# One-hot gate matmuls in peer_gates: half of each token group moved to float32r high/low pairs, with low-part ratios computed in advance

A Trainium2 kernel in raw Bass, reviewed for correctness before it was run.

## The reference

~~~python
import math
import jax, jax.numpy as jnp
from jax import lax
import numpy as np
D_MODEL = 1024
BATCH = 1
SEQ = 1024
DEPTH = 1
DEC_BATCH = 8
DEC_SEQ = 4
PAST_LEN = 8192
PAGE_SIZE = 128
GLA_WIDTH = D_MODEL // 2
S5_WIDTH = D_MODEL - GLA_WIDTH
GLA_HEADS = 4
GLA_DV = GLA_WIDTH // GLA_HEADS
GLA_DK = GLA_DV // 2
GLA_RANK = 16
GLA_TAU = 16.0
GLA_CHUNK = 64
S5_GROUP_CH = 16
S5_GROUPS = S5_WIDTH // S5_GROUP_CH
S5_STATE = 64
PEER_KEYS = 128
PEER_EXPERTS = PEER_KEYS * PEER_KEYS
PEER_HEADS = 8
PEER_DQ = 256
PEER_TOPK = 16
PEER_BLOCK = 128
EPS = 1e-6
SPLIT_SIZES = (GLA_HEADS * GLA_DK, GLA_HEADS * GLA_DK, GLA_WIDTH, GLA_WIDTH, GLA_RANK, S5_WIDTH)
IN_COLS = sum(SPLIT_SIZES)
SPLIT_POINTS = tuple(int(v) for v in np.cumsum(SPLIT_SIZES)[:-1])
kernel_name = 'hymba_gla_s5_peer_step'
def rmsnorm(x, gain):
    xf = x.astype(jnp.float32)
    y = xf * lax.rsqrt(jnp.mean(xf * xf, axis=-1, keepdims=True) + EPS)
    return (y * gain.astype(jnp.float32)).astype(x.dtype)
def gla_mixer(q, k, v, log_a, s0):
    f32 = jnp.float32
    B, L, H, _ = q.shape
    C = math.gcd(L, GLA_CHUNK)
    n = L // C
    def to_chunks(t):
        return t.astype(f32).reshape(B, n, C, H, t.shape[-1]).transpose(1, 0, 3, 2, 4)
    qc, kc, vc, ac = map(to_chunks, (q * (GLA_DK ** -0.5), k, v, log_a))
    causal = jnp.tril(jnp.ones((C, C), dtype=bool))[:, :, None]
    def step(S, inp):
        qb, kb, vb, ab = inp
        b = jnp.cumsum(ab, axis=2)
        o_inter = jnp.einsum('bhcd,bhde->bhce', qb * jnp.exp(b), S)
        diff = b[:, :, :, None, :] - b[:, :, None, :, :]
        decay = jnp.exp(jnp.where(causal, diff, -jnp.inf))
        scores = jnp.einsum('bhid,bhijd,bhjd->bhij', qb, decay, kb)
        o = o_inter + jnp.einsum('bhij,bhje->bhie', scores, vb)
        b_last = b[:, :, -1:, :]
        S_new = jnp.exp(b_last[:, :, 0, :])[..., None] * S + jnp.einsum(
            'bhcd,bhce->bhde', kb * jnp.exp(b_last - b), vb)
        return S_new, o
    S_fin, o = lax.scan(step, s0.astype(f32), (qc, kc, vc, ac))
    o = o.transpose(1, 0, 3, 2, 4).reshape(B, L, H, vc.shape[-1])
    return o, S_fin
def s5_mixer(u, s_re, s_im, lam_re, lam_im, log_dt, b_re, b_im, c_re, c_im, d_skip):
    f32 = jnp.float32
    Bsz, L, _ = u.shape
    ug = u.astype(f32).reshape(Bsz, L, S5_GROUPS, S5_GROUP_CH)
    dt = jnp.exp(log_dt.astype(f32))[:, None]
    lr, li = lam_re.astype(f32), lam_im.astype(f32)
    mag = jnp.exp(lr * dt)
    ab_re, ab_im = mag * jnp.cos(li * dt), mag * jnp.sin(li * dt)
    den = lr * lr + li * li
    nr, ni = ab_re - 1.0, ab_im
    f_re = (nr * lr + ni * li) / den
    f_im = (ni * lr - nr * li) / den
    br, bi = b_re.astype(f32), b_im.astype(f32)
    bb_re = f_re[..., None] * br - f_im[..., None] * bi
    bb_im = f_re[..., None] * bi + f_im[..., None] * br
    bu_re = jnp.einsum('blgc,gpc->blgp', ug, bb_re)
    bu_im = jnp.einsum('blgc,gpc->blgp', ug, bb_im)
    sr, si = s_re.astype(f32), s_im.astype(f32)
    bu_re = bu_re.at[:, 0].add(ab_re * sr - ab_im * si)
    bu_im = bu_im.at[:, 0].add(ab_re * si + ab_im * sr)
    a_re = jnp.broadcast_to(ab_re, bu_re.shape)
    a_im = jnp.broadcast_to(ab_im, bu_im.shape)
    def combine(e1, e2):
        a1r, a1i, b1r, b1i = e1
        a2r, a2i, b2r, b2i = e2
        return (a1r * a2r - a1i * a2i,
                a1r * a2i + a1i * a2r,
                a2r * b1r - a2i * b1i + b2r,
                a2r * b1i + a2i * b1r + b2i)
    _, _, h_re, h_im = lax.associative_scan(combine, (a_re, a_im, bu_re, bu_im), axis=1)
    y = (jnp.einsum('blgp,gcp->blgc', h_re, c_re.astype(f32))
         - jnp.einsum('blgp,gcp->blgc', h_im, c_im.astype(f32)))
    y = y + d_skip.astype(f32).reshape(S5_GROUPS, S5_GROUP_CH) * ug
    return y.reshape(Bsz, L, S5_WIDTH), h_re[:, -1], h_im[:, -1]
def peer_ffn(h, w_query, sub_keys, expert_u, expert_v):
    f32 = jnp.float32
    Bsz, L, D = h.shape
    T = Bsz * L
    ht = h.reshape(T, D)
    q = (ht @ w_query).reshape(T, PEER_HEADS, 2, PEER_DQ // 2)
    s = jnp.einsum('thpd,hpnd->thpn', q, sub_keys).astype(f32)
    top_s, top_i = lax.top_k(s, PEER_TOPK)
    cand_s = top_s[:, :, 0, :, None] + top_s[:, :, 1, None, :]
    cand_i = top_i[:, :, 0, :, None] * PEER_KEYS + top_i[:, :, 1, None, :]
    cand_s = cand_s.reshape(T, PEER_HEADS, PEER_TOPK * PEER_TOPK)
    cand_i = cand_i.reshape(T, PEER_HEADS, PEER_TOPK * PEER_TOPK)
    fin_s, pos = lax.top_k(cand_s, PEER_TOPK)
    fin_i = jnp.take_along_axis(cand_i, pos, axis=-1)
    gate = jax.nn.softmax(fin_s, axis=-1)
    idx = fin_i.reshape(T, PEER_HEADS * PEER_TOPK)
    gate = gate.reshape(T, PEER_HEADS * PEER_TOPK).astype(h.dtype)
    pad = (-T) % PEER_BLOCK
    nb = (T + pad) // PEER_BLOCK
    xb = jnp.pad(ht, ((0, pad), (0, 0))).reshape(nb, PEER_BLOCK, D)
    ib = jnp.pad(idx, ((0, pad), (0, 0))).reshape(nb, PEER_BLOCK, -1)
    gb = jnp.pad(gate, ((0, pad), (0, 0))).reshape(nb, PEER_BLOCK, -1)
    def block(args):
        xk, ik, gk = args
        act = jax.nn.gelu(jnp.einsum('tkd,td->tk', expert_u[ik], xk))
        return jnp.einsum('tk,tkd->td', gk * act, expert_v[ik])
    out = lax.map(block, (xb, ib, gb))
    return out.reshape(nb * PEER_BLOCK, D)[:T].reshape(Bsz, L, D)
def decoder_layer(x, s_gla, s_re, s_im, norm1, w_in, w_a2, b_a2, gla_norm,
                  lam_re, lam_im, log_dt, b_re, b_im, c_re, c_im, d_skip,
                  w_glu, b_glu, w_out, norm2, peer_wq, peer_keys, peer_u, peer_v):
    Bsz, L, _ = x.shape
    h = rmsnorm(x, norm1)
    proj = h @ w_in
    q, k, v, g, a_lr, u = jnp.split(proj, SPLIT_POINTS, axis=-1)
    log_a = jax.nn.log_sigmoid((a_lr @ w_a2 + b_a2).astype(jnp.float32)) / GLA_TAU
    q = q.reshape(Bsz, L, GLA_HEADS, GLA_DK)
    k = k.reshape(Bsz, L, GLA_HEADS, GLA_DK)
    v = v.reshape(Bsz, L, GLA_HEADS, GLA_DV)
    log_a = log_a.reshape(Bsz, L, GLA_HEADS, GLA_DK)
    o_gla, s_gla_new = gla_mixer(q, k, v, log_a, s_gla)
    o_gla = rmsnorm(o_gla.astype(x.dtype), gla_norm).reshape(Bsz, L, GLA_WIDTH) * jax.nn.silu(g)
    y_s5, sre_new, sim_new = s5_mixer(u, s_re, s_im, lam_re, lam_im, log_dt,
                                      b_re, b_im, c_re, c_im, d_skip)
    z = jax.nn.gelu(y_s5.astype(x.dtype))
    o_s5 = z * jax.nn.sigmoid(z @ w_glu + b_glu)
    x = x + jnp.concatenate([o_gla, o_s5], axis=-1) @ w_out
    x = x + peer_ffn(rmsnorm(x, norm2), peer_wq, peer_keys, peer_u, peer_v)
    return (x, s_gla_new.astype(s_gla.dtype), sre_new.astype(s_re.dtype), sim_new.astype(s_im.dtype))
def setup_inputs(seed: int = 0) -> dict:
    key = jax.random.key(seed)
    ks = iter(jax.random.split(key, 40))
    f32 = jnp.float32
    def nrm(shape, scale):
        return scale * jax.random.normal(next(ks), shape, f32)
    Ld = DEPTH
    n_idx = jnp.arange(S5_STATE, dtype=f32)
    return {
        'x_prompt': nrm((BATCH, SEQ, D_MODEL), 1.0),
        'x_sample': nrm((DEC_BATCH, DEC_SEQ, D_MODEL), 1.0),
        'state_gla': nrm((Ld, DEC_BATCH, GLA_HEADS, GLA_DK, GLA_DV), 4.0),
        'state_s5_re': nrm((Ld, DEC_BATCH, S5_GROUPS, S5_STATE), 1.0),
        'state_s5_im': nrm((Ld, DEC_BATCH, S5_GROUPS, S5_STATE), 1.0),
        'norm1': 1.0 + nrm((Ld, D_MODEL), 0.02),
        'w_in': nrm((Ld, D_MODEL, IN_COLS), D_MODEL ** -0.5),
        'w_a2': nrm((Ld, GLA_RANK, GLA_HEADS * GLA_DK), GLA_RANK ** -0.5),
        'b_a2': 2.0 + nrm((Ld, GLA_HEADS * GLA_DK), 0.1),
        'gla_norm': 1.0 + nrm((Ld, GLA_HEADS, GLA_DV), 0.02),
        's5_lam_re': -0.5 + nrm((Ld, S5_GROUPS, S5_STATE), 0.01),
        's5_lam_im': math.pi * n_idx + nrm((Ld, S5_GROUPS, S5_STATE), 0.01),
        's5_log_dt': jax.random.uniform(next(ks), (Ld, S5_GROUPS), f32, math.log(1e-3), math.log(1e-1)),
        's5_b_re': nrm((Ld, S5_GROUPS, S5_STATE, S5_GROUP_CH), (2 * S5_GROUP_CH) ** -0.5),
        's5_b_im': nrm((Ld, S5_GROUPS, S5_STATE, S5_GROUP_CH), (2 * S5_GROUP_CH) ** -0.5),
        's5_c_re': nrm((Ld, S5_GROUPS, S5_GROUP_CH, S5_STATE), (2 * S5_STATE) ** -0.5),
        's5_c_im': nrm((Ld, S5_GROUPS, S5_GROUP_CH, S5_STATE), (2 * S5_STATE) ** -0.5),
        's5_d': nrm((Ld, S5_WIDTH), 1.0),
        'w_glu': nrm((Ld, S5_WIDTH, S5_WIDTH), S5_WIDTH ** -0.5),
        'b_glu': nrm((Ld, S5_WIDTH), 0.02),
        'w_out': nrm((Ld, D_MODEL, D_MODEL), D_MODEL ** -0.5),
        'norm2': 1.0 + nrm((Ld, D_MODEL), 0.02),
        'peer_wq': nrm((Ld, D_MODEL, PEER_HEADS * PEER_DQ), D_MODEL ** -0.5),
        'peer_keys': nrm((Ld, PEER_HEADS, 2, PEER_KEYS, PEER_DQ // 2), (PEER_DQ // 2) ** -0.5),
        'peer_u': nrm((Ld, PEER_EXPERTS, D_MODEL), D_MODEL ** -0.5),
        'peer_v': nrm((Ld, PEER_EXPERTS, D_MODEL), PEER_HEADS ** -0.5),
        'final_norm': 1.0 + nrm((D_MODEL,), 0.02),
    }
def reference(x_prompt, x_sample, state_gla, state_s5_re, state_s5_im, norm1, w_in, w_a2, b_a2,
              gla_norm, s5_lam_re, s5_lam_im, s5_log_dt, s5_b_re, s5_b_im, s5_c_re, s5_c_im, s5_d,
              w_glu, b_glu, w_out, norm2, peer_wq, peer_keys, peer_u, peer_v, final_norm):
    xp, xs = x_prompt, x_sample
    gp, rp, ip, gs, rs, is_ = [], [], [], [], [], []
    for l in range(DEPTH):
        params = (norm1[l], w_in[l], w_a2[l], b_a2[l], gla_norm[l], s5_lam_re[l], s5_lam_im[l],
                  s5_log_dt[l], s5_b_re[l], s5_b_im[l], s5_c_re[l], s5_c_im[l], s5_d[l],
                  w_glu[l], b_glu[l], w_out[l], norm2[l], peer_wq[l], peer_keys[l], peer_u[l], peer_v[l])
        zg = jnp.zeros((xp.shape[0], GLA_HEADS, GLA_DK, GLA_DV), xp.dtype)
        zs = jnp.zeros((xp.shape[0], S5_GROUPS, S5_STATE), xp.dtype)
        xp, g_new, r_new, i_new = decoder_layer(xp, zg, zs, zs, *params)
        gp.append(g_new); rp.append(r_new); ip.append(i_new)
        xs, g_new, r_new, i_new = decoder_layer(xs, state_gla[l], state_s5_re[l], state_s5_im[l], *params)
        gs.append(g_new); rs.append(r_new); is_.append(i_new)
    y_prompt = rmsnorm(xp, final_norm)
    y_sample = rmsnorm(xs, final_norm)
    return (y_prompt, y_sample, jnp.stack(gp), jnp.stack(rp), jnp.stack(ip),
            jnp.stack(gs), jnp.stack(rs), jnp.stack(is_))
_drawn_inputs = setup_inputs
def setup_inputs(seed=0):
    import zlib
    import numpy as np
    out = dict(_drawn_inputs(seed))
    spreads = {}
    factors = {'gla_norm': 9.349,
     's5_lam_re': 47.456,
     'b_glu': 73.714,
     'final_norm': 21.918,
     'norm2': 11.021}
    for name, (base, spread) in spreads.items():
        noise = np.random.default_rng([zlib.crc32(name.encode()), seed]).standard_normal(out[name].shape)
        drawn = base * np.exp(spread * noise) if base else spread * noise
        out[name] = __import__('jax').numpy.asarray(drawn.astype(out[name].dtype))
    for name, factor in factors.items():
        out[name] = (out[name] * factor).astype(out[name].dtype)
    return out
~~~

## The kernel before

This version passed the check below.

Parts that the change does not touch are left out, as marked.

~~~python
import math
from contextlib import ExitStack
import concourse.bass as bass
from concourse import mybir
ALU = mybir.AluOpType
ACT = mybir.ActivationFunctionType
AX = mybir.AxisListType
F32 = mybir.dt.float32
F32R = mybir.dt.float32r
I32 = mybir.dt.int32
U32 = mybir.dt.uint32
U16 = mybir.dt.uint16
P = 128
D = 1024
KD = D // P
SEQ = 1024
NSEQ, SLEN = 8, 4
TS = NSEQ * SLEN
T = SEQ + TS
NTP = SEQ // P
NT = NTP + 1
NW = T // 3
H, DK, DV = 4, 64, 128
GC = 64
RANK = 16
TAU = 16.0
G, GCH, ST = 32, 16, 64
GP = G // 2
SC = 8
NM = SEQ // SC
NMS = NM + NSEQ
W4 = 512
EPS = 1e-6
ALIGN = 64
NK = 128
PH = 8
TOPK = 16
NE = NK * NK
NSEL = PH * TOPK
QC, KC, VC, GTC, AC, UC = 0, 256, 512, 1024, 1536, 1552
def rows(t):
    return P if t < NTP else TS
def to_boundary(ctx, nc, name, taken, side="left", boundary=ALIGN):
    if taken % boundary:
        ctx.enter_context(nc.sbuf_tensor("gap_" + name, [P, (boundary - taken % boundary) // 4], F32, side=side))
LIVE_SEMS = []
def new_sem(nc, name):
    LIVE_SEMS.append(nc.alloc_semaphore(name))
# ... lines 49 to 59 left out
TWO_PI = (6.28125, 0.0019350051879882812, 3.0199159819567e-07)
ROUND = 1.5 * 2 ** 23
class Zones:
    def __init__(self, ctx, nc, sizes):
        self.room = {}
        for name, n in sizes:
            self.room[name] = ctx.enter_context(nc.sbuf_tensor("zone_" + name, [P, n], F32))
# ... lines 67 to 69 left out
OUTER = (("o_b", 4 * T),)
KEPT = (("qk", 4 * T), ("v", NT * W4), ("g", GP * 2 * (SC + 1) * GCH), ("s_all", 4 * T))
INNER = (("la", G * P), ("u", 2 * GP * NMS), ("z_t", 4 * T))
NPAR, NPAR_C = 2, 2
CA = G * GCH // P
class Shapes:
    def __init__(self, ctx, nc):
        def sb(name, shape):
            return ctx.enter_context(nc.sbuf_tensor("sh_" + name, shape, F32))
# ... lines 79 to 111 left out
class Params:
    def __init__(self, ctx, nc):
        def sb(name, shape):
            return ctx.enter_context(nc.sbuf_tensor("s5_" + name, shape, F32))
# ... lines 116 to 132 left out
def norm1(nc, A, tiles, gain, h_t, params, weights):
    with ExitStack() as ctx:
        def sb(name, shape, dt=F32):
            return ctx.enter_context(nc.sbuf_tensor("n1_" + name, shape, dt))
# ... lines 137 to 150 left out
        tp = [ctx.enter_context(nc.psum_tensor(f"n1_tp{b}", [P, KD // 2, P], F32)) for b in range(4)]
        tg = ctx.enter_context(nc.psum_tensor("n1_tg", [P, KD], F32))
        tq = ctx.enter_context(nc.psum_tensor("n1_tq", [P, 3 * GP + G], F32))
# ... lines 154 to 257 left out
WP = 256
PIECES_IN = (UC, UC + WP, QC, QC + WP, VC, VC + WP, GTC, GTC + WP)
NPAIR = NT // 2 + 1
A_USES = (("u", 2 * NPAIR, "act"), ("qk", 12, "act"), ("alr", 3, "act"), ("la", 6, "dve"), ("v", 2 * NPAIR, "act"),
          ("g", 2 * NPAIR, "act"))
B_USES = (("c", 1, "dve"), ("b", 8, "act"), ("k", 8, "act"), ("ut", 8, "dve"), ("us", 1, "dve"), ("s0", 1, "dve"),
          ("v", 16, "act"), ("y", 8, "act"), ("ys", 8, "act"), ("fin", 1, "dve"), ("z", SC, "dve"), ("zs", 1, "dve"),
          ("glu", 12, "act"))
class Banks:
    def __init__(self, ctx, nc, tag, uses):
        self.bank = [ctx.enter_context(nc.psum_tensor(f"{tag}{b}", [P, W4], F32)) for b in range(4)]
# ... lines 269 to 280 left out
def front(nc, A, O, h_t, params, w, w_loaded, zones, us_nat, shapes, fac, fac_s):
    with ExitStack() as ctx:
        def sb(name, shape, dt=F32):
            return ctx.enter_context(nc.sbuf_tensor("fr_" + name, shape, dt))
        def sem(name):
            return new_sem(nc, "fr_" + name)
        NA = 8
# ... lines 288 to 350 left out
        NY = GP // 2
# ... lines 352 to 648 left out
        def _(dve):
# ... lines 650 to 744 left out
            for h in range(2):
                own = slice(ST * h, ST * h + ST)
                nc.vector.tensor_copy(bbz[own, 0, h:G:2, :], ba[own, 0, :, SC - 1, :]).then_inc(step, 1)
                nc.vector.tensor_scalar(bbz[own, 1, h:G:2, :], ba[own, 1, :, SC - 1, :], -1.0, None, ALU.mult).then_inc(step, 1)
                s.up(2)
            dve.wait_ge(shaped, 1)
# ... lines 751 to 845 left out
            for j in range(SLEN):
                ins = nc.vector.tensor_copy(z_t[:, :, SEQ + j:T:SLEN], bank[:, j * 4 * NSEQ:(j + 1) * 4 * NSEQ]
                                            .rearrange("p (c m) -> p c m", c=4))
            ins.then_inc(pb.taken["dve"], 1)
            dve.wait_ge(pb.taken["dve"], pb.taken_by(pb.number("zs", 0))[1])
            for n in range(12):
                c, tok = n // 3, slice(n % 3 * NW, (n % 3 + 1) * NW)
                dve.wait_ge(pb.taken["act"], pb.taken_by(pb.number("glu", n))[1])
                nc.vector.tensor_tensor(o_b[:, c, tok], z_t[:, c, tok], sg[n % 2], ALU.mult).then_inc(o_ready, 1)
            NCH = SEQ // GC
            dve.wait_ge(la_absd, 1)
            nc.vector.tensor_scalar(la_t, la_t, 0.0, None, ALU.min).then_inc(step, 1)
            s.up()
            dve.wait_ge(la_logged, 1)
# ... lines 860 to 867 left out
            for c in range(2):
# ... lines 869 to 871 left out
                nc.vector.tensor_tensor(t2[:, c, 0:SEQ].rearrange("p (n s) -> p n s", s=GC), b,
                                        mid.broadcast_to([P, NCH, GC]), ALU.subtract).then_inc(diffed, 1)
                nc.vector.tensor_copy(t2[:, c, SEQ:T], t1[:, c, SEQ:T]).then_inc(diffed, 1)
                nc.vector.tensor_copy(df[:, 0, c, :].unsqueeze(2), mid).then_inc(diffed, 1)
                nc.vector.tensor_tensor(df[:, 1, c, :].unsqueeze(2), end, mid, ALU.subtract).then_inc(diffed, 1)
            dve.wait_ge(factored, 2)
            dve.wait_ge(qz_zero, H)
# ... lines 879 to 883 left out
def gla_out(nc, qk_t, qz, v_sb, g_sb, fac, fac_s, shapes, gla_norm, state_in, state_prompt, state_sample,
            o_b, w_out, x_tiles, x2_tiles, ss2, lead):
    with ExitStack() as ctx:
        def sb(name, shape, dt=F32):
            return ctx.enter_context(nc.sbuf_tensor("gl_" + name, shape, dt))
        def ps(name, shape):
            return ctx.enter_context(nc.psum_tensor("gl_" + name, shape, F32))
# ... lines 891 to 896 left out
        S = sb("S", [P, 2, DV])
# ... lines 898 to 932 left out
        LAG = 2
# ... lines 934 to 1090 left out
        def _(dve):
# ... lines 1092 to 1101 left out
            def state(t, c):
# ... lines 1103 to 1105 left out
                for p in range(2):
                    ins = nc.vector.tensor_scalar(Sm[c][:, p, :], S[:, p, :], fac[:, 0, p, n:n + 1], None, ALU.mult)
                ins.then_inc(decayed, 1)
                if c == 0:
                    dve.wait_ge(kv_done, t + 1)
                for p in range(2):
                    ins = nc.vector.tensor_scalar(kvf[:, p, :], kvp[:, c, p, :], fac[:, 1, p, n:n + 1], None, ALU.mult)
                ins.then_inc(kv_read, 1)
                dve.wait_ge(kv_read, n + 1)
                dve.wait_ge(decayed, n + 1)
                for p in range(2):
                    ins = nc.vector.scalar_tensor_tensor(out=S[:, p, :], in0=S[:, p, :], scalar=fac[:, 2, p, n:n + 1],
                                                         in1=kvf[:, p, :], op0=ALU.mult, op1=ALU.add)
                ins.then_inc(s_ready, 1)
                dve.wait_ge(s_ready, n + 1)
            def norm(t):
# ... lines 1122 to 1126 left out
                dve.wait_ge(step, 2 * t + 1)
                nc.vector.reciprocal(rinv[0:r], ssum[0:r]).then_inc(step, 1)
                dve.wait_ge(stded, t + 1)
                if t >= 2:
# ... lines 1131 to 1150 left out
            def split_samples():
                for h in range(H):
                    ins = nc.vector.tensor_tensor(qs[:, h], seq_col[:],
                                                  qz[:, h, SEQ:T].unsqueeze(1).broadcast_to([P, NSEQ, TS]), ALU.mult)
                ins.then_inc(q_split, 1)
                for s in range(NSEQ):
                    ins = nc.vector.tensor_scalar(vs[:, s], v_sb[0:TS, NTP, :].rearrange("p (h e) -> p h e", h=H),
                                                  seq_row[:, s:s + 1], None, ALU.mult)
                ins.then_inc(v_split, 1)
            def new_states(g):
                dve.wait_ge(kvs_done, g + 1)
# ... lines 1162 to 1170 left out
            for t in range(NT):
                r = rows(t)
                dve.wait_ge(k_turned, t + 1)
                if t < NTP:
                    for c in range(2):
                        own = slice(c * GC, (c + 1) * GC)
                        ins = nc.vector.tensor_copy(k_nat[t % 2][own, c], kp[own])
                    ins.then_inc(k_stored, 1)
                else:
                    nc.vector.tensor_copy(k_nat[t % 2][0:r, 0], kp[0:r]).then_inc(k_stored, 1)
# ... lines 1181 to 1204 left out
PARTS = ((0, 0), (0, 1), (1, 0))
NU = 2 * PH
NEG = -3.0e38
ORDER = (2, 3, 4, 5, 6, 7, 0, 1, 7)
HALF_P = P // 2
LAST = P - HALF_P + TS
HEIGHTS = (P,) * 5 + (HALF_P, P, P, LAST)
FIRSTS = tuple(ORDER[s] * P + (HALF_P if s == NT - 1 else 0) for s in range(NT))
ND = 6
TD = sum(HEIGHTS[:ND])
NSP = 2
TSP = NSP * P + LAST
WB = TD // 2
NB3 = (WB, WB, TSP)
PACKS = ((0, P - HALF_P), (P - HALF_P, TS))
NXS = NSP + len(PACKS)
PACKED = sum(P // n for _, n in PACKS)
PACK_AT = (NSP * NSEL, NSP * NSEL + PACKS[0][1])
COLS = NSP * NSEL + LAST
V_EARLY = 36
# ... lines 1225 to 1239 left out
VISITS = (6, 7, 0, 8, 1, 2, 3, 4, 5)
class Lead:
    def __init__(self, ctx, nc, gain, wq):
        self.ctx, self.gain, self.wq = ctx, gain, wq
        self.x_in, self.wide_in, self.w_in = (nc.alloc_semaphore("lead_" + n) for n in ("x_in", "wide_in", "w_in"))
        self.stored = [nc.alloc_semaphore(f"lead_stored{b}") for b in range(3)]
    def sems(self):
        return [self.x_in, self.wide_in, self.w_in] + self.stored
    def place(self, nc):
        to_boundary(self.ctx, nc, "right", 32, "right", 256)
        self.room = self.ctx.enter_context(nc.sbuf_tensor("lead", [P, 3, D], F32, side="right"))
# ... lines 1251 to 1254 left out
    def load(self, sp, x2_tiles):
        self.in_memory(sp, ORDER[VISITS[0]])
        sp.dma_start(self.x, x2_tiles[ORDER[VISITS[0]]]).then_inc(self.x_in, 16)
        sp.dma_start(self.wide, self.gain.rearrange("(o d) -> o d", o=1).broadcast_to([P, D])).then_inc(self.wide_in, 16)
        sp.dma_start(self.raw, wq_block(self.wq, 0)).then_inc(self.w_in, 16)
def peer_scores(nc, lead, up, tiles, ss2, wq, keys, h_d, xs, s_sb, keys_room, idx, gate, raw):
    with ExitStack() as ctx:
        def sb(name, shape, dt=F32):
            return ctx.enter_context(nc.sbuf_tensor("pq_" + name, shape, dt))
        def sem(name):
            return new_sem(nc, "pq_" + name)
        HALF = KD // 2
        NX, NHN = 4, 3
# ... lines 1268 to 1278 left out
        with ExitStack() as early:
            h_s = early.enter_context(nc.sbuf_tensor("h_s", [P, 2, KD, TSP], F32R, side="right"))
        q_t1 = ctx.enter_context(nc.sbuf_tensor("pq_q_t1", [P, TD], F32, side="right"))
        room = ctx.enter_context(nc.sbuf_tensor("pq_choice", [P, Choice.SIZE], F32, side="right"))
# ... lines 1283 to 1286 left out
        turn = [ctx.enter_context(nc.psum_tensor(f"pq_tp{b}", [P, W4], F32)) for b in range(4)]
        psc = turn[0:2]
        pq = [ctx.enter_context(nc.psum_tensor(f"pq_pq{b}", [P, W4], F32)) for b in range(3)]
        pk = ctx.enter_context(nc.psum_tensor("pq_pk", [P, 4, P], F32))
# ... lines 1291 to 1314 left out
        FIRST_P, FEW_FROM_VISIT = 3, 5
        KEYS_AT = {2: 0, 3: 1, 4: 2, 5: 3}
        SECOND_W = 2
# ... lines 1318 to 1366 left out
        def _(pe):
            pe.wait_ge(shaped, 1)
            def turn_tile(i):
# ... lines 1370 to 1372 left out
                for half in range(2):
                    n = 2 * i + half
                    if n >= 4:
                        pe.wait_ge(low, n - 3)
                    for k in range(HALF):
                        c = (half * HALF + k) * P
# ... lines 1379 to 1387 left out
            def project(b, n):
                at = number(b, n)
                pe.wait_ge(w_lo, b + 1)
                pe.wait_ge(low, 2 * (VISITS.index(NT - 1) + 1) if b < NU else 2 * NT)
                if at >= 3:
                    pe.wait_ge(q_stored, at - 2)
# ... lines 1394 to 1438 left out
        def _(act):
            def high_w(b):
                act.wait_ge(w_loaded[room_of(b)], 16 * loads_by(b))
                if b >= 2:
                    act.wait_ge(q_done, number(b - 2, 1 if b - 2 >= NU else 0) + 1)
                nc.scalar.activation(w[b % 2][0][:], raws[room_of(b)][:], ACT.Copy).then_inc(w_hi, 1)
            def high_tile(i):
                s = VISITS[i]
                r = height(s)
                h, c = home(s)
                for half in range(2):
                    n = 2 * i + half
                    act.wait_ge(turned, n + 1)
                    nc.scalar.activation(h[0][:, half * HALF:(half + 1) * HALF, c:c + r],
                                         turn[n % 4][:].rearrange("p (k t) -> p k t", t=P)[:, :, 0:r], ACT.Copy).then_inc(high, 1)
            def keep(b, n):
                c, at = b % NU, number(b, n)
# ... lines 1456 to 1460 left out
                out = q_few[c % 2] if b < NU else q_t[c % 2][:, n * WB:(n + 1) * WB]
                nc.scalar.activation(out, pq[at % 3][:, 0:WB], ACT.Copy).then_inc(q_stored, 1)
            act.wait_ge(inverted, 1)
            nc.scalar.activation(rstd[:], rinv[:], ACT.Sqrt).then_inc(rooted, 1)
# ... lines 1465 to 1486 left out
        def _(dve):
            def low_w(b):
                dve.wait_ge(w_hi, b + 1)
                nc.vector.tensor_tensor(w[b % 2][1][:], raws[room_of(b)][:], w[b % 2][0][:].bitcast(F32), ALU.subtract).then_inc(w_lo, 1)
            def norm(i):
                s = VISITS[i]
# ... lines 1493 to 1505 left out
            def low_tile(i):
# ... lines 1507 to 1509 left out
                for half in range(2):
                    n = 2 * i + half
                    ks = slice(half * HALF, (half + 1) * HALF)
                    dve.wait_ge(high, n + 1)
                    nc.vector.tensor_tensor(h[1][:, ks, c:c + r], turn[n % 4][:].rearrange("p (k t) -> p k t", t=P)[:, :, 0:r],
                                            h[0][:, ks, c:c + r].bitcast(F32), ALU.subtract).then_inc(low, 1)
            def keep_keys(n):
                dve.wait_ge(k_turned, n + 1)
# ... lines 1518 to 1540 left out
            dve.wait_ge(meaned, 1)
            nc.vector.reciprocal(rinv[:], mean[:]).then_inc(inverted, 1)
            dve.wait_ge(rooted, 1)
            dve.wait_ge(lead.wide_in, 16)
# ... lines 1545 to 1575 left out
            for q in range(len(FIRST_CHOICE)):
                choice.tile(dve, q, lambda point: beside(PART * q + point))
            store(NU - 1)
class Up:
    NB = 3
    NU_IN = 3
    def __init__(self, ctx, nc, lead, u_d, act_d):
        def sem(name):
            return nc.alloc_semaphore("up_" + name)
        self.nc, self.u_d, self.act_d = nc, u_d, act_d
        self.u_sb = [lead.room[:, b] for b in range(self.NU_IN)]
        self.ident = ctx.enter_context(nc.sbuf_tensor("up_ident", [P, P], F32))
# ... lines 1588 to 1592 left out
    def place(self, ctx, nc, h):
        def sb(name, shape, dt=F32):
            return ctx.enter_context(nc.sbuf_tensor("up_" + name, shape, dt, side="right"))
# ... lines 1596 to 1598 left out
        self.pa = [ctx.enter_context(nc.psum_tensor(f"up_pa{b}", [P, W4], F32)) for b in range(2)]
    def place_turns(self, ctx, nc):
        self.pt = [ctx.enter_context(nc.psum_tensor(f"up_pt{b}", [P, W4], F32)) for b in range(4)]
# ... lines 1602 to 1626 left out
    def up(self, pe, n, c):
# ... lines 1628 to 1635 left out
        mm.then_inc(self.a_done, 1)
    def high(self, act, n, half):
        if n >= self.NB:
            act.wait_ge(self.a_done, 2 * (n - self.NB + 1))
        act.wait_ge(self.turned, 2 * n + half + 1)
        self.nc.scalar.activation(self.ut[n % self.NB][0][:, 4 * half:4 * half + 4, :],
                                  self.turn_bank(n, half)[:].rearrange("p (k s) -> p k s", k=4), ACT.Copy).then_inc(self.ut_hi, 1)
    def gelu(self, act, n, c):
        act.wait_ge(self.a_done, 2 * n + c + 1)
        if n >= 1:
            self.is_kept(act, n - 1, c)
        self.nc.scalar.activation(self.a_sb[c][:], self.pa[c][:, 0:WB], ACT.Gelu_apprx_tanh).then_inc(self.a_act, 1)
    def low(self, dve, n, half):
        k = slice(4 * half, 4 * half + 4)
        dve.wait_ge(self.ut_hi, 2 * n + half + 1)
        self.nc.vector.tensor_tensor(self.ut[n % self.NB][1][:, k, :], self.turn_bank(n, half)[:].rearrange("p (k s) -> p k s", k=4),
                                     self.ut[n % self.NB][0][:, k, :].bitcast(F32), ALU.subtract).then_inc(self.ut_lo, 1)
class Rows:
    def __init__(self, ctx, nc, tag, table, idx, first, count, given, more):
        self.nc, self.table, self.idx, self.first, self.count = nc, table, idx, first, count
        self.buf = given + [ctx.enter_context(nc.sbuf_tensor(f"{tag}_row{b}", [P, D], F32))[:] for b in range(more)]
# ... lines 1657 to 1659 left out
    def fetch(self, pool, i):
        self.fetch_of(pool, i, self.table, self.first + i)
    def dot(self, dve, i, xs, raw):
        self.dot_of(dve, i, self.first + i, xs, raw)
    def add(self, dve, i, w, acc):
        self.add_of(dve, i, self.first + i, w, acc)
    def fetch_of(self, pool, i, table, col):
        if i >= self.n:
            pool.wait_ge(self.used, i - self.n + 1)
        pool.indirect_dma_start(self.buf[i % self.n], None, table,
                                bass.IndirectOffsetOnAxis(ap=self.idx[:, col:col + 1], axis=0)
                                ).then_inc(self.fetched[i % self.n], 16)
    def dot_of(self, dve, i, col, xs, raw):
        row = self.buf[i % self.n]
        dve.wait_ge(self.fetched[i % self.n], 16 * (i // self.n + 1))
        self.nc.vector.tensor_tensor_reduce(row, row, xs[:, slot_of(col), :], 1.0, 0.0, ALU.mult, ALU.add,
                                            raw[:, col:col + 1]).then_inc(self.used, 1)
    def add_of(self, dve, i, col, w, acc):
        dve.wait_ge(self.fetched[i % self.n], 16 * (i // self.n + 1))
# ... lines 1679 to 1683 left out
PART = 28
EX_POINT = 20
FIRST_CHOICE = (6, 7)
CHOICE = (8, 0, 1, 2, 3, 4, 5)
A_TILE = 9
UP_TOPK = A_TILE * len(CHOICE) + 1
UP_GATES = NK - UP_TOPK
ROWS_A_TILE = 21
ROWS_TOPK = ROWS_A_TILE * len(CHOICE)
FEW, FEW_FROM = 4, 3
FEW_AT = FEW_FROM * TOPK
PAIRS = FEW_AT + (TOPK - FEW_FROM) * FEW
BLOCKS = ((0, FEW_FROM, TOPK, 0), (FEW_FROM, TOPK, FEW, FEW_AT))
# ... lines 1697 to 1700 left out
class Choice:
    SIZE = 4872
    def __init__(self, nc, tag, room, s_sb, sel_t, idx, gate, order):
        self.nc, self.s_sb, self.sel_t, self.idx, self.gate, self.order = nc, s_sb, sel_t, idx, gate, order
        self.sparse = sum(t >= ND for t in order)
        taken = 0
        def part(n):
            nonlocal taken
            taken += n
# ... lines 1710 to 1730 left out
    def make_places(self):
        self.nc.gpsimd.iota(self.places, [[1, TOPK], [0, PH * TOPK]], base=0, channel_multiplier=0,
                            allow_small_or_imprecise_dtypes=True).then_inc(self.shaped, 1)
    def exponent(self, act, q):
        act.wait_ge(self.ex_in, q + 1)
# ... lines 1736 to 1748 left out
    def tile(self, dve, q, beside):
# ... lines 1750 to 1762 left out
        units = [(a, i) for a in range(PH) for i in range(2)]
        def did(ins):
            ins.then_inc(self.step, 1)
            done.up()
        def settle():
# ... lines 1768 to 1880 left out
def peer_topk(nc, s_sb, sel_t, u_d, up, xs, idx, gate, raw):
    with ExitStack() as ctx:
        room = ctx.enter_context(nc.sbuf_tensor("tk_choice", [P, Choice.SIZE], F32))
# ... lines 1884 to 1886 left out
        pt = ctx.enter_context(nc.psum_tensor("tk_pt", [P, 4, P], F32))
# ... lines 1888 to 1945 left out
        def _(dve):
# ... lines 1947 to 1955 left out
            for q in range(len(CHOICE)):
                choice.tile(dve, q, lambda point: beside(q, point))
            for m in range(lows_by(len(CHOICE) - 1, PART - 1), 2 * UP_TOPK):
                up.low(dve, 2 + m // 2, m % 2)
GE = 6
RING = 8
WCH = 64
NCH = TD // WCH
BT = 4
NHB = 3
BANKS = TD // BT
PIECES = 4
STEPS = 3 * UP_GATES
EARLY = 18
LAST_WRITES = tuple(STEPS - EARLY + 2 + 3 * piece for piece in range(PIECES))
class Lower:
    def __init__(self, ctx, nc, up, v_d, w_d, act_d):
        self.ctx, self.nc, self.v_d, self.w_d, self.act_d = ctx, nc, v_d, w_d, act_d
        self.room = ctx.enter_context(nc.sbuf_tensor("room", [P, NK * WCH], F32, side="right"))
        own = [self.room[:, 0:2 * D], self.room[:, 2 * D:2 * D + 4 * TD], self.room[:, 2 * D + 4 * TD:2 * D + 8 * TD]]
        self.v = [own[0][:, b * D:(b + 1) * D] for b in range(2)]
        self.w = [own[1][:, 2 * b * TD:2 * (b + 1) * TD].rearrange("j (c m t) -> j c m t", m=2, t=WCH) for b in range(2)]
        self.a = [own[2][:, 2 * b * TD:2 * (b + 1) * TD].rearrange("j (m t) -> j m t", m=2) for b in range(2)]
        self.v_in, self.w_in, self.a_in = ([new_sem(nc, f"{x}_in{b}") for b in range(2)] for x in "vwa")
        self.v_hi, self.v_lo, self.mul, self.w_hi, self.w_lo = (
# ... lines 1981 to 1984 left out
    def place_first(self, nc):
        self.wx = [self.ctx.enter_context(nc.sbuf_tensor("lo_wx0", [P, 2 * TD], F32R, side="right"))[:]]
    def place(self, ctx, nc):
        def sb(name, shape):
            return ctx.enter_context(nc.sbuf_tensor("lo_" + name, shape, F32R))[:]
# ... lines 1990 to 2002 left out
    def high_v(self, act, m):
        act.wait_ge(self.v_in[m % 2], 16 * (m // 2 + 1))
        self.nc.scalar.activation(self.vx[m % RING][0], self.v[m % 2], ACT.Copy).then_inc(self.v_hi, 1)
    def high_w(self, act, m):
        act.wait_ge(self.mul, m + 1)
        self.nc.scalar.activation(self.wx[m % RING][:, 0:TD].rearrange("j (c t) -> j c t", t=WCH),
                                  self.w[m // 2 % 2][:, :, m % 2], ACT.Copy).then_inc(self.w_hi, 1)
    def low_v(self, dve, m):
        vh, vl = self.vx[m % RING]
        dve.wait_ge(self.v_hi, m + 1)
        self.nc.vector.tensor_tensor(vl, self.v[m % 2], vh.bitcast(F32), ALU.subtract).then_inc(self.v_lo, 1)
    def low_w(self, dve, m):
        w, wx = self.w[m // 2 % 2][:, :, m % 2], self.wx[m % RING].rearrange("j (c t) -> j c t", t=WCH)
# ... lines 2016 to 2029 left out
def peer_gates(nc, sel_t, w_d, u_d, v_d, up, lead, xs, x2_first, idx, gate, raw, lower):
    with ExitStack() as ctx:
        def sb(name, shape, dt=F32):
            return ctx.enter_context(nc.sbuf_tensor("pg_" + name, shape, dt))
        def sem(name):
            return new_sem(nc, "pg_" + name)
        BC = WCH // BT
        NR = COLS - ROWS_TOPK + V_EARLY
        def v_before(i):
            return V_EARLY * i // NR
        iota = sb("iota", [P, P])
        with ExitStack() as hots:
            hot_i, hot_j = (hots.enter_context(nc.sbuf_tensor("pg_hot_" + x, [P, NHB, BT, P], F32, side="right")) for x in "ij")
        lower.place_first(nc)
        wb = [lower.room[:].rearrange("p (i t) -> p i t", t=WCH), sb("wb1", [P, NK, WCH])]
        rows = Rows(ctx, nc, "gr", u_d, idx, 0, NR, [], 4)
        active, weighed, acc_in = sem("active"), sem("weighed"), sem("acc_in")
        pw = [ctx.enter_context(nc.psum_tensor(f"pg_pw{b}", [P, BT, P], F32)) for b in range(2)]
        shaped, hot, made, stored = sem("shaped"), sem("hot"), sem("made"), sem("stored")
        wrote = [sem(f"wrote{b}") for b in range(2)]
        wrote_first, wrote_last = sem("wrote_first"), sem("wrote_last")
        block = ctx.enter_context(nc.Block())
        @block.gpsimd
        def _(pool):
            nc.gpsimd.iota(iota[:], [[1, P]], base=0, channel_multiplier=0,
                           allow_small_or_imprecise_dtypes=True).then_inc(shaped, 1)
            for i in range(NR):
                n = v_before(i)
                if v_before(i + 1) > n:
                    rows.fetch_of(pool, i, v_d, n)
# ... lines 2060 to 2062 left out
        def _(sp):
# ... lines 2064 to 2073 left out
            for s in range(STEPS):
# ... lines 2075 to 2087 left out
                if s in LAST_WRITES:
                    piece = LAST_WRITES.index(s)
                    if piece == 0:
                        sp.wait_ge(stored, BANKS)
                    write(NCH - 1, piece)
                if s == STEPS - 6:
                    all_wrote()
                    lower.load_wa(sp, 0)
                    lower.load_v(sp, 0)
                    lower.load_v(sp, 1)
                if s == STEPS - 3:
                    lower.load_wa(sp, 1)
            sp.wait_ge(wrote_last, 16 * (PIECES - 1))
        @block.vector
        def _(dve):
            dve.wait_ge(active, 1)
            nc.vector.tensor_tensor(gate[:, 0:NSEL], gate[:, 0:NSEL], raw[:, 0:NSEL], ALU.mult).then_inc(weighed, 1)
            dve.wait_ge(shaped, 1)
            def one_hots(g):
                if g >= NHB:
                    dve.wait_ge(made, g - NHB + 1)
                hb = g % NHB
                nc.vector.tensor_tensor(hot_j[:, hb], iota[:].unsqueeze(1).broadcast_to([P, BT, P]),
                                        sel_t[:, 1, g * BT:(g + 1) * BT].unsqueeze(2).broadcast_to([P, BT, P]),
                                        ALU.is_equal)
                for j in range(BT):
                    tok = slice(g * BT + j, g * BT + j + 1)
                    ins = nc.vector.tensor_scalar(hot_i[:, hb, j, :], iota[:], sel_t[:, 0, tok], sel_t[:, 2, tok],
                                                  ALU.is_equal, ALU.mult)
                ins.then_inc(hot, 1)
            for s in range(STEPS + 2):
                if s < STEPS:
                    for g in groups_at(s):
                        one_hots(g)
                n, k = UP_TOPK + (s - 2) // 3, (s - 2) % 3
                if s >= 2 and k == 1 and n + 2 < NK:
                    up.low(dve, n + 2, 0)
                    up.low(dve, n + 2, 1)
                if s < STEPS:
                    for i in range(NR * s // (STEPS - 2), min(NR, NR * (s + 1) // (STEPS - 2))):
# ... lines 2128 to 2139 left out
        def _(pe):
            for s in range(STEPS):
                n, k = UP_TOPK + s // 3, s % 3
                if k == 0:
                    up.up(pe, n, 0)
                if k == 1 and n + 2 < NK:
                    up.turn(pe, n + 2, 0)
                    up.turn(pe, n + 2, 1)
                if k == 2:
                    up.up(pe, n, 1)
                for g in groups_at(s):
                    pe.wait_ge(hot, g + 1)
                    if g >= 2:
                        pe.wait_ge(stored, g - 1)
                    for j in range(BT):
                        mm = nc.tensor.matmul(pw[g % 2][:, j, :], hot_j[:, g % NHB, j, :], hot_i[:, g % NHB, j, :],
                                              start=True, stop=True)
                    mm.then_inc(made, 1)
        @block.scalar
        def _(act):
            nc.scalar.activation(raw[:, 0:NSEL], raw[:, 0:NSEL], ACT.Gelu_apprx_tanh).then_inc(active, 1)
            for s in range(STEPS):
                n, k = UP_TOPK + s // 3, s % 3
                if k == 0:
                    up.gelu(act, n, 0)
                if k == 1 and n + 2 < NK:
                    up.high(act, n + 2, 0)
                    up.high(act, n + 2, 1)
                if k == 2 and n < NK - 1:
                    up.gelu(act, n, 1)
                for g in groups_at(s):
                    c, t0 = g // BC, g % BC * BT
                    if c >= 2 and t0 == 0:
                        act.wait_ge(wrote[buffer_of(c)], 16 * PIECES * (c // 2))
                    act.wait_ge(made, g + 1)
                    nc.scalar.activation(wb[buffer_of(c)][:, :, t0:t0 + BT].rearrange("p i t -> p t i"), pw[g % 2][:],
                                         ACT.Copy).then_inc(stored, 1)
            act.wait_ge(up.a_done, 2 * (NK - 2))
            lower.high_v(act, 0)
            act.wait_ge(made, BANKS)
            lower.high_w(act, 0)
SIZES = (GE,) * (NK // GE - 1) + (4, 4)
NG = len(SIZES)
OUTS = 2 * ND
HALF_OUTS = OUTS // 2
OUT_SLOTS = (ND - 1,) + tuple(range(ND - 1))
NBANKS = 8
BASE = OUTS * (NG - 1)
FOLD_REST, FOLD_HALF = BASE + HALF_OUTS, BASE + HALF_OUTS + 4
FIRST_OF = tuple(sum(SIZES[0:g]) for g in range(NG))
PLACES = [(g, half, e) for g in range(NG) for half in range(1 if g == NG - 1 else 2) for e in range(SIZES[g])]
TICKS = len(PLACES) - SIZES[-1]
AHEAD = 13
STEPS_AT = (2, 2, 2, 2, 1, 1, 1, 1, 1, 1, 2, 2)
ROOM_AT = (3, 8, 8, 8, 7, 7, 7, 12, 12, 12, 3, 3)
ROWS_FROM, ROWS_TO = 6, TICKS
FINAL = (6, 7, 0, 1, 8, 2, 5, 3, 4)
# ... lines 2197 to 2208 left out
def peer_down(nc, v_d, up, lead, lower, x2_tiles, acc, acc_s, idx, gate, raw, final_norm, y_tiles):
    with ExitStack() as ctx:
        def sb(name, shape, dt=F32):
            return ctx.enter_context(nc.sbuf_tensor("pd_" + name, shape, dt))
# ... lines 2213 to 2217 left out
        banks = [ctx.enter_context(nc.psum_tensor(f"pd_po{b}", [P, W4], F32)) for b in range(NBANKS - 2)] + up.pa
# ... lines 2219 to 2234 left out
        def _(sp):
# ... lines 2236 to 2260 left out
            for i, (first, n) in enumerate(PACKS):
                sp.dma_start(acc_s[0:n, NSP + i, :], x2_tiles[NT - 1][first:first + n]).then_inc(accs_in, 16)
            for m in range(8, NK):
                load(m)
            sp.wait_ge(rows_v.used, COLS - V_EARLY)
            sp.dma_start(gain, final_norm.rearrange("(o d) -> o d", o=1).broadcast_to([P, D])).then_inc(gain_loaded, 16)
            for i, s in enumerate(FINAL):
                sp.wait_ge(ready, i + 1)
                if s == NT - 1:
                    for (first, n), y in zip(PACKS, y_tiles[s]):
                        sp.dma_start(y, x_s[first:first + n]).then_inc(written, 16)
                else:
                    sp.dma_start(y_tiles[s][0], tile(s)).then_inc(written, 16)
# ... lines 2274 to 2293 left out
        def _(act):
            nc.scalar.activation(raw[:, NSEL:], raw[:, NSEL:], ACT.Gelu_apprx_tanh).then_inc(active, 1)
            for m in range(1, NK):
                if m >= RING:
# ... lines 2298 to 2306 left out
            def square(i):
# ... lines 2308 to 2314 left out
                else:
                    act.wait_ge(rows_v.used, COLS - V_EARLY)
                if i >= 1:
                    act.wait_ge(summed, i)
# ... lines 2319 to 2328 left out
        def _(dve):
# ... lines 2330 to 2341 left out
            def inverse(i):
# ... lines 2343 to 2345 left out
                dve.wait_ge(meaned, i + 1)
                nc.vector.reciprocal(rinv[0:r, i:i + 1], ss[0:r, i:i + 1]).then_inc(inverted, 1)
            def weigh(i):
                s = FINAL[i]
# ... lines 2350 to 2353 left out
            def take(at, out):
                for half in range(2):
                    dve.wait_ge(filled, at + half + 1)
                    nc.vector.tensor_copy(out[:, half * W4:(half + 1) * W4], banks[(at + half) % NBANKS][0:out.shape[0], :]
                                          ).then_inc(emptied, 1)
            def make(first, last):
                for i in range(first, last):
                    (lower.multiply, lower.low_v, lower.low_w)[i % 3](dve, i // 3)
            make(3, made_by(0))
            dve.wait_ge(active, 1)
            nc.vector.tensor_tensor(gate[:, NSEL:], gate[:, NSEL:], raw[:, NSEL:], ALU.mult).then_inc(weighed, 1)
            dve.wait_ge(weighed, 1)
            for tick, (g, half, e) in enumerate(PLACES):
# ... lines 2367 to 2408 left out
        def _(pe):
# ... lines 2410 to 2451 left out
            pe.wait_ge(shaped, PACKED)
            pe.wait_ge(rows_v.used, COLS - V_EARLY)
            fold_into(FOLD_REST, LAST, [(fold[i], acc_s[:, NSP + i, :]) for i in range(len(PACKS))])
            for o in range(HALF_OUTS, OUTS):
# ... lines 2456 to 2462 left out
def mixers(nc, A, O, x_tiles, x2_tiles, ss2, lead):
    with ExitStack() as ctx:
        zones = Zones(ctx, nc, OUTER + KEPT)
        shapes = Shapes(ctx, nc)
        fac = ctx.enter_context(nc.sbuf_tensor("fac", [P, 3, 2, SEQ // GC], F32))
        fac_s = ctx.enter_context(nc.sbuf_tensor("fac_s", [P, 2, NSEQ], F32))
        with ExitStack() as c3:
            h_t = c3.enter_context(nc.sbuf_tensor("h_t", [P, KD, T], F32))
            w = [c3.enter_context(nc.sbuf_tensor(f"pj_w{b}", [P, KD, WP], F32)) for b in range(2)]
# ... lines 2472 to 2476 left out
            us_nat = c3.enter_context(nc.sbuf_tensor("us_nat", [TS, W4], F32))
# ... lines 2478 to 2484 left out
def build(nc, A, O):
# ... lines 2486 to 2488 left out
    x2_d = nc.dram_tensor("x2_d", [NT * P, D], F32).ap()
    w_d = nc.dram_tensor("w_d", [NK, NCH, NK, WCH], F32).ap()
    act_d = nc.dram_tensor("act_d", [NK, NK, TD], F32).ap()
    x2_tiles = [x2_d[t * P:t * P + rows(t), :] for t in range(NT)]
    u_d, v_d = A["peer_u"][0], A["peer_v"][0]
    with nc.allow_non_contiguous_dma(reason="biases and S5 parameters, a few kilobytes"):
# ... lines 2495 to 2497 left out
        with ExitStack() as ctx:
            ss2 = ctx.enter_context(nc.sbuf_tensor("ss2", [P, NT], F32))
# ... lines 2500 to 2503 left out
            chosen = ctx.enter_context(nc.sbuf_tensor("chosen", [P, 3, COLS], F32))
# ... lines 2505 to 2508 left out
            xs = ctx.enter_context(nc.sbuf_tensor("xs", [P, NXS, D], F32))
            with ExitStack() as c1:
                h_d = [c1.enter_context(nc.sbuf_tensor(f"h_d{x}", [P, KD, TD], F32R)) for x in "hl"]
                sel_t = c1.enter_context(nc.sbuf_tensor("sel_t", [P, 3, TD], F32))
                with ExitStack() as c2:
                    s_sb = c2.enter_context(nc.sbuf_tensor("s_sb", [P, NT, NU, NK], F32))
# ... lines 2515 to 2523 left out
            acc = ctx.enter_context(nc.sbuf_tensor("acc", [P, ND, D], F32))
            peer_down(nc, v_d, up, lead, lower, x2_order, acc, xs, idx, gate, raw, A["final_norm"], y_order)
_INS = ['x_prompt', 'x_sample', 'state_gla', 'state_s5_re', 'state_s5_im', 'norm1', 'w_in', 'w_a2', 'b_a2', 'gla_norm',
        's5_lam_re', 's5_lam_im', 's5_log_dt', 's5_b_re', 's5_b_im', 's5_c_re', 's5_c_im', 's5_d', 'w_glu', 'b_glu',
        'w_out', 'norm2', 'peer_wq', 'peer_keys', 'peer_u', 'peer_v', 'final_norm']
_OUTS = [(1, SEQ, D), (NSEQ, SLEN, D), (1, 1, H, DK, DV), (1, 1, G, ST), (1, 1, G, ST),
         (1, NSEQ, H, DK, DV), (1, NSEQ, G, ST), (1, NSEQ, G, ST)]
def kernel(**inputs):
# ... lines 2532 to 2536 left out
    for name in _INS:
        a = _np.ascontiguousarray(inputs[name])
        arrays[f"in_{name}_dram"] = a
        args[name] = nc.dram_tensor(f"in_{name}_dram", a.shape, F32, kind="ExternalInput").ap()
    outs = [nc.dram_tensor(f"out_{i}_dram", shape, F32, kind="ExternalOutput").ap() for i, shape in enumerate(_OUTS)]
# ... lines 2542 to 2545 left out
~~~

## The change

Building the dense gate matrix takes one fp32 matmul per token. For two of the four tokens in each group, the new code replaces it with two float32r matmuls: one with the gate rounded to float32r, one with the remainder. The Vector engine computes remainder/rounded for all such tokens once, up front. The Scalar engine then derives each low operand by scaling the high one-hot by that per-partition ratio. The ratios live in a small new buffer and in the last 32 columns of `raw`, which are filled only late in the phase.

~~~diff
--- before.py
+++ after.py
@@ -1964,8 +1964,9 @@
 BT = 4
 NHB = 3
 BANKS = TD // BT
 PIECES = 4
+FIRST_SHARES = 32
 STEPS = 3 * UP_GATES
 EARLY = 18
 LAST_WRITES = tuple(STEPS - EARLY + 2 + 3 * piece for piece in range(PIECES))
 class Lower:
@@ -2038,13 +2039,24 @@
         def v_before(i):
             return V_EARLY * i // NR
         iota = sb("iota", [P, P])
         with ExitStack() as hots:
-            hot_i, hot_j = (hots.enter_context(nc.sbuf_tensor("pg_hot_" + x, [P, NHB, BT, P], F32, side="right")) for x in "ij")
+            def hot_room(name, shape, dt):
+                return hots.enter_context(nc.sbuf_tensor("pg_hot_" + name, shape, dt, side="right"))
+            hot_i = hot_room("i", [P, NHB, BT // 2, P], F32)
+            hot_h = hot_room("h", [P, NHB, BT // 2, P], F32R)
+            hot_j = hot_room("j", [P, NHB, BT, P], F32R)
+            hot_l = hot_room("l", [P, 2, BT // 2, P], F32R)
+            shares = hot_room("shares", [P, BANKS * BT // 2 - FIRST_SHARES], F32)
         lower.place_first(nc)
         wb = [lower.room[:].rearrange("p (i t) -> p i t", t=WCH), sb("wb1", [P, NK, WCH])]
         rows = Rows(ctx, nc, "gr", u_d, idx, 0, NR, [], 4)
         active, weighed, acc_in = sem("active"), sem("weighed"), sem("acc_in")
+        rounded, shared, low = sem("rounded"), sem("shared"), sem("low")
+        pieces = [(0, FIRST_SHARES, raw[:, COLS - FIRST_SHARES:COLS]), (FIRST_SHARES, BANKS * BT // 2, shares[:])]
+        def share_of(n):
+            return raw[:, COLS - FIRST_SHARES + n:COLS - FIRST_SHARES + n + 1] if n < FIRST_SHARES else (
+                shares[:, n - FIRST_SHARES:n - FIRST_SHARES + 1])
         pw = [ctx.enter_context(nc.psum_tensor(f"pg_pw{b}", [P, BT, P], F32)) for b in range(2)]
         shaped, hot, made, stored = sem("shaped"), sem("hot"), sem("made"), sem("stored")
         wrote = [sem(f"wrote{b}") for b in range(2)]
         wrote_first, wrote_last = sem("wrote_first"), sem("wrote_last")
@@ -2102,8 +2114,28 @@
         def _(dve):
             dve.wait_ge(active, 1)
             nc.vector.tensor_tensor(gate[:, 0:NSEL], gate[:, 0:NSEL], raw[:, 0:NSEL], ALU.mult).then_inc(weighed, 1)
             dve.wait_ge(shaped, 1)
+            n_split = BANKS * BT // 2
+            split = sel_t[:, 2, :].rearrange("p (g h b) -> p g h b", h=2, b=BT // 2)[:, :, 1, :]
+            high = hot_h[:].rearrange("p a b n -> p (a b n)")[:, 0:n_split]
+            part = hot_i[:].rearrange("p a b n -> p (a b n)")[:, 0:n_split]
+            def by_group(x):
+                return x.rearrange("p (g b) -> p g b", b=BT // 2)
+            nc.vector.tensor_copy(by_group(high), split).then_inc(rounded, 1)
+            dve.wait_ge(rounded, 1)
+            nc.vector.tensor_scalar(part, high.bitcast(F32), 1e-30, None, ALU.max).then_inc(rounded, 1)
+            for first, last, out in pieces:
+                ins = nc.vector.tensor_tensor(by_group(out), split[:, first * 2 // BT:last * 2 // BT],
+                                              by_group(high[:, first:last]).bitcast(F32), ALU.subtract)
+            ins.then_inc(rounded, 1)
+            dve.wait_ge(rounded, 3)
+            nc.vector.reciprocal(part, part).then_inc(rounded, 1)
+            dve.wait_ge(rounded, 4)
+            for first, last, out in pieces:
+                ins = nc.vector.tensor_tensor(out, out, part[:, first:last], ALU.mult)
+            ins.then_inc(shared, 1)
+            dve.wait_ge(shared, 1)
             def one_hots(g):
                 if g >= NHB:
                     dve.wait_ge(made, g - NHB + 1)
                 hb = g % NHB
@@ -2111,9 +2143,10 @@
                                         sel_t[:, 1, g * BT:(g + 1) * BT].unsqueeze(2).broadcast_to([P, BT, P]),
                                         ALU.is_equal)
                 for j in range(BT):
                     tok = slice(g * BT + j, g * BT + j + 1)
-                    ins = nc.vector.tensor_scalar(hot_i[:, hb, j, :], iota[:], sel_t[:, 0, tok], sel_t[:, 2, tok],
+                    out = hot_h[:, hb, j - BT // 2, :] if j >= BT // 2 else hot_i[:, hb, j, :]
+                    ins = nc.vector.tensor_scalar(out, iota[:], sel_t[:, 0, tok], sel_t[:, 2, tok],
                                                   ALU.is_equal, ALU.mult)
                 ins.then_inc(hot, 1)
             for s in range(STEPS + 2):
                 if s < STEPS:
@@ -2150,15 +2183,31 @@
                 for g in groups_at(s):
                     pe.wait_ge(hot, g + 1)
                     if g >= 2:
                         pe.wait_ge(stored, g - 1)
-                    for j in range(BT):
-                        mm = nc.tensor.matmul(pw[g % 2][:, j, :], hot_j[:, g % NHB, j, :], hot_i[:, g % NHB, j, :],
-                                              start=True, stop=True)
+                    for j in range(BT // 2):
+                        nc.tensor.matmul(pw[g % 2][:, j, :], hot_j[:, g % NHB, j, :].bitcast(F32), hot_i[:, g % NHB, j, :],
+                                         start=True, stop=True)
+                    pe.wait_ge(low, g + 1)
+                    for j in range(BT // 2, BT):
+                        one = hot_j[:, g % NHB, j, :]
+                        nc.tensor.matmul(pw[g % 2][:, j, :], one, hot_h[:, g % NHB, j - BT // 2, :], start=True, stop=False)
+                        mm = nc.tensor.matmul(pw[g % 2][:, j, :], one, hot_l[:, g % 2, j - BT // 2, :], start=False, stop=True)
                     mm.then_inc(made, 1)
         @block.scalar
         def _(act):
             nc.scalar.activation(raw[:, 0:NSEL], raw[:, 0:NSEL], ACT.Gelu_apprx_tanh).then_inc(active, 1)
+            def low_parts(g):
+                if g == 0:
+                    act.wait_ge(shared, 1)
+                act.wait_ge(hot, g + 1)
+                if g >= 2:
+                    act.wait_ge(made, g - 1)
+                for j in range(BT // 2):
+                    ins = nc.scalar.activation(hot_l[:, g % 2, j, :], hot_h[:, g % NHB, j, :].bitcast(F32), ACT.Copy,
+                                               scale=share_of(g * BT // 2 + j))
+                ins.then_inc(low, 1)
+            low_parts(0)
             for s in range(STEPS):
                 n, k = UP_TOPK + s // 3, s % 3
                 if k == 0:
                     up.gelu(act, n, 0)
@@ -2167,8 +2216,10 @@
                     up.high(act, n + 2, 1)
                 if k == 2 and n < NK - 1:
                     up.gelu(act, n, 1)
                 for g in groups_at(s):
+                    if g + 1 < BANKS:
+                        low_parts(g + 1)
                     c, t0 = g // BC, g % BC * BT
                     if c >= 2 and t0 == 0:
                         act.wait_ge(wrote[buffer_of(c)], 16 * PIECES * (c // 2))
                     act.wait_ge(made, g + 1)
~~~

## The check

The check is the build for the chip, then a run in the instruction-level simulator with its race detector on. The run must end, and the outputs must be finite and agree with the reference within bounds. The ways it can end:

A. it passes
B. a data race: two accesses to the same memory (SBUF, PSUM or DRAM) that nothing orders, a PSUM bank conflict among them
C. a semaphore race: a wait that different increments can meet, or an increment or clear that is not ordered with a wait and can change what the wait sees
D. deadlock or hang: instructions wait on each other for ever, whether the build finds the cycle, the simulator stops, or the run times out
E. NaN or inf turns up in an output or on the way
F. wrong values: finite, but they differ from the reference by more than the check allows
G. a read of memory that was never written or still holds another tile's data, or an access out of bounds
H. the build refuses the kernel: no space, an operand or instruction that the hardware rules do not allow, or a check of the builder such as low-precision accumulation
I. the chip stops the program with an error

## The review, before the run

**Sizes.** TD = 704, BANKS = 176 and n_split = 352. COLS = 352, so `raw[:, 320:352]` holds shares 0..31 and `shares` holds the other 320. `high` and `part` take 352 of 768 flat columns. `split` is [P, 176, 2], and the pieces slice it 0:16 and 16:176. Token 4g+2+j maps to share 2g+j in both `split` and `share_of`. The shapes agree.

**Preparation on the Vector engine.**
- The copy raises `rounded` to 1, the max to 2, the second subtraction to 3 and the reciprocal to 4.
- The waits are 1 before reading `high`, 3 before the in-place reciprocal, and 4 before the multiply.
- `shared` is awaited before `one_hots(0)` overwrites `hot_h` and `hot_i`, so every same-engine read-after-write and write-after-read is fenced.

**hot_h, hot_i, hot_j (three slots).** `one_hots(g)` waits for `made` ≥ g-2. PE raises `made` only after `pe.wait_ge(low, ...)`, so ACT's read of the slot is covered as well as PE's.

**hot_l (two slots).** `low_parts(g)` waits for `made` ≥ g-1, so group g-2, the slot's last reader, has finished. `low` rises once per group, 176 in all.

**Deadlock.**
- ACT now needs `hot` g+2 before it stores group g.
- The Vector engine reaches `one_hots(g+1)` with `made` ≥ g-1 and `up.low` work two steps behind ACT. Neither needs group g stored.
- PE's wait on `low` g+1 is met before ACT waits for `made` g.
- `low_parts(0)` needs only `active` and `shaped` → `shared` → `hot` 1. No cycle appears.

**Shares in `raw`.** Row dots in this phase fill columns 147..351. Column 320 comes at about i = 203, near step 160. ACT reads the borrowed columns for groups 0..15 only. By step 160 the Vector engine has passed a `made` wait far above 16, which implies `low` 16. The final Gelu over `raw[:, NSEL:]` therefore sees only dot results.

**PSUM.** In each bank the pair is `start=True, stop=False` followed at once by `start=False`. The next `start=True` clears bits only after the previous column block is complete. The Trainium skill's PSUM page says such a matmul clears bits over the bank, not data, so finished blocks survive. Bank parity and the `stored` wait are unchanged.

**Overlay with `lo_wx0`.** `lower.place_first` reuses the top 5632 bytes of the hot area, now `hot_i` and most of `hot_h`. ACT writes there only after `act.wait_ge(made, BANKS)`, which covers PE's reads and its own.

**Numerics.** The one-hot is exact, and high plus rounded low keeps roughly fp32 accuracy. A zero gate gives 0 · 1e30 = 0, and the max keeps the reciprocal finite. This relies on `tensor_copy` and `tensor_scalar` rounding alike into F32R.

**Operands.** Both matmul operands are F32, via `.bitcast(F32)`, or both F32R. Every F32R operand is written through an F32R output. `ACT.Copy` with a [P, 1] scale pointer fits the Trainium skill's ScalarE page, which allows scale as a per-partition operand.

**Least trusted: space.**
- The hot area grows from 12288 to 15616 bytes per partition. Its stack closes before `wb1` and the row buffers are allocated, so the allocator would not notice those growing into it.
- Visible right-side allocations, with `up`'s hidden buffers estimated, come to about 72704 bytes. The left side comes to about 124352.
- The Trainium skill's SBUF page gives about 208 KiB usable. That leaves little more than the new area needs, so it fits with very little to spare.
- Hidden small tensors could eat that margin, and `shares` would then collide with a row buffer. Moving just 32 shares into `raw` looks like a deliberate fit to this limit.

Chances: A 0.79, B 0.07, C 0.01, D 0.02, E 0.01, F 0.04, G 0.01, H 0.04, I 0.01.

Forecast: A.

## The result

The version passed the check. It also gave the right result on a Trainium2 chip.

## Which parts matter

Each of these was run through the same check:

- the change without its part at lines 2154 to 2156 (from `for j in range(BT):`) of the kernel before: was refused by the build ("AssertionError: matmul: lhsT has dtype dt.float32r and rhs dt.float32; when either input is float32 or float32r both must have the same dtype (the compiler back end fails NEFF generation with NCC_IBIR034 "Mixing of 32-bit and non-32-bit Matmult inputs not supported"); tensor_copy one operand into a tile of the other's dtype /   line 2588, in kernel: build(nc, args, outs) /   line 2568, in build: peer_gates(nc, sel_t, w_d, u_d, v_d, up, lead, xs, x2_order[ND], idx, gate, raw, lower)")
- the change without its part at lines 2161 to 2171 (from `for s in range(STEPS):`) of the kernel before: deadlocked ("DeadlockException: Deadlock detected! / simulate(): machine quiescent with 26 timeline(s) still parked — deadlock: /   core 0 I-13746: parked on SemWait { wait: SyncWait { sync_type: semaphore, id: 128, ant_name: Some("gr_used"), wait_mode: sem_ge_imm, wait_value: Some(4), wait_reg: None }, receive_overhead_ns: 8 }")

## Why

The version passed the check and gave the right result on a Trainium2 chip. The riskiest places hold for these reasons.

**The handshake on `low`.** PE runs `pe.wait_ge(low, g + 1)` between the two halves of a group.
- ACT raises `low` to g+1 in `low_parts(g)`. For group 0 it issues that call before its loop, and for later groups in its trip for group g-1, ahead of that trip's wait for `made` g. So the supply comes before the wait for `made` g+1, which depends on it.
- The run without lines 2161 to 2171 deadlocked. That range covers both insertions on ACT, so `low` is never raised.
- In code order, PE then parks in group 0 before its second half, and `made` stays 0. ACT waits for `made` 1. The Vector engine passes groups 0 to 2 and stops at `made` 1 in `one_hots(3)`.
- With one group per step, its row ranges for steps 0 to 2 are i = 0, 1 and 2, so three rows are used. With four row buffers, the fetch of i = 7 needs `used` at 4. That matches the printed wait on `gr_used`, which is a symptom rather than the root. `groups_at` is left out, so one group per step is an inference that the number fits.

**Operand types.** `hot_j` is now F32R and serves both halves.
- The first half reads it through `.bitcast(F32)` beside the F32 `hot_i`. The second half pairs it with F32R operands.
- Keeping the old matmul loop was refused by the build, because lhsT was float32r and rhs float32.

**Slot reuse.**
- `hot_l` has two slots, and `act.wait_ge(made, g - 1)` means group g-2 has been multiplied. ACT has already waited for the same count before storing group g-2, in the trip before, so this wait repeats what its program order gives.
- `hot_h` has three slots and a second reader, ACT. The existing wait `made` ≥ g-2 covers it, because PE raises `made` for group g-3 only after `low` g-2.

**Accumulation in one bank.** Each pair is `start=True, stop=False` followed at once by `start=False, stop=True`.
- By the Trainium skill's PSUM page, a starting matmul clears the written-bits of the whole bank in its quadrants and leaves the data.
- Issuing both high matmuls before both low ones would clear the first token's bits. On the chip its low part would then replace the sum instead of adding to it (not run).

**The ratio.** The product `hot_h` · (g-r)/r restores g-r, up to rounding, if the copy and the one-hot instruction round g to the same r.
- `ALU.max` with 1e-30 keeps the reciprocal finite, so a zero gate gives 0. Without it the product would be 0 · inf (not run).
- The max also assumes gates that are not negative, which fits a softmax.

**Shares in `raw`.** Shares 0 to 31 serve groups 0 to 15.
- The Vector engine cannot start `one_hots(18)` before `made` 16, which implies `low` 16. By the visible row schedule, and if the left-out lines take the columns from 147 up in order, the dots reach column 320 around step 160.

**Not settled.** The build and the race detector accept the layout, but no run shows how many bytes are spare. The gain in speed is not shown either.

## On a chip

The simulator alone would leave open whether the chip rounds to float32r alike in `tensor_copy` and `tensor_scalar`, on which the ratio rests; no skill page settles that. The reported Trainium2 run gave the right result, so any difference did not matter there. The written-bits behaviour behind the high/low pairs is given as measured on trn2 by the Trainium skill's PSUM page.

## The review in hindsight

The review was right. The deciding step was the order on ACT: "PE's wait on `low` g+1 is met before ACT waits for `made` g". The run that deadlocked without the ACT part shows that PE's progress does depend on that supply. The operand check, "Both matmul operands are F32, via `.bitcast(F32)`, or both F32R", is the rule the build enforced when the old matmul loop was kept.

One step was thinner than it reads. "No cycle appears" rests on the Vector engine reaching group g+1 without `up` work that ACT does only after group g. That holds if consecutive groups are no more than about three steps apart, and the review did not state the condition. `groups_at` is left out, but SP's wait for all 176 stored groups at its own step 176 makes it very likely.

The space estimate was marked as resting on hidden sizes. The pass shows no harmful overlap and does not confirm how many bytes are spare.

## What to carry to other kernels

When a new engine stage is put between a producer and a matmul, check that the stage's call for group g is issued before that engine's first wait that depends on group g. Recount every ring with the extra reader included. When a shared operand changes to float32r, visit each matmul that uses it, because the build refuses a float32r operand beside a float32 one. When several accumulations share a PSUM bank and quadrant, finish each start/continue pair before the next start.
